# A change to a kernel

A Trainium2 kernel in raw Bass. Each change is traced through the code before it is run; then its result is given, and at the end why.

## The inputs

From the reference program:

~~~python
D_MODEL = 2048
BATCH = 1
SEQ = 256
DEPTH = 1
CTX_LEN = 256
GRID_W = 64
EPS = 1e-6
F32 = jnp.float32
S5_WIDTH = D_MODEL // 2
S5_GROUP = 16
S5_GROUPS = S5_WIDTH // S5_GROUP
S5_STATE = 64
SCAN_CHUNK = 128
LRU_WIDTH = D_MODEL // 2
LRU_HEADS = 16
LRU_BLOCK = LRU_WIDTH // LRU_HEADS
LRU_C = 8.0
CONV_W = 4
CONV_PAD_LO = (CONV_W - 1) // 2
CONV_PAD_HI = CONV_W - 1 - CONV_PAD_LO
N_KEYS = 128
N_EXPERTS = N_KEYS * N_KEYS
PEER_HEADS = 8
PEER_TOPK = 16
PEER_DKEY = 256
PEER_HALF = PEER_DKEY // 2
TOKEN_BLOCK = 128
IN_WIDTH = S5_WIDTH + 2 * LRU_WIDTH + 2 * D_MODEL
kernel_name = 'hybrid_s5_rglru_peer_dit'
~~~

The reference program's inputs, by name, type and shape:

~~~text
x: float32 [1, 256, 2048]
c: float32 [1, 2048]
ctx: float32 [1, 256, 2048]
c_ctx: float32 [2048]
w_ada: float32 [1, 2048, 12288]
b_ada: float32 [1, 12288]
g_norm1: float32 [1, 2048]
w_in: float32 [1, 2048, 7168]
s5_a_re: float32 [1, 2, 64, 64]
s5_a_im: float32 [1, 2, 64, 64]
s5_log_dt: float32 [1, 2, 64]
s5_b_re: float32 [1, 2, 64, 64, 16]
s5_b_im: float32 [1, 2, 64, 64, 16]
s5_c_re: float32 [1, 2, 64, 16, 64]
s5_c_im: float32 [1, 2, 64, 16, 64]
s5_d: float32 [1, 1024]
s5_w_glu: float32 [1, 1024, 1024]
lru_conv_w: float32 [1, 4, 1024]
lru_conv_b: float32 [1, 1024]
lru_lambda: float32 [1, 2, 1024]
lru_w_r: float32 [1, 2, 16, 64, 64]
lru_b_r: float32 [1, 2, 1024]
lru_w_i: float32 [1, 2, 16, 64, 64]
lru_b_i: float32 [1, 2, 1024]
w_proj_a: float32 [1, 1024, 2048]
w_proj_b: float32 [1, 1024, 2048]
w_out: float32 [1, 2048, 2048]
g_norm2: float32 [1, 2048]
peer_w_query: float32 [1, 2048, 2048]
peer_sub_keys: float32 [1, 2, 128, 128]
peer_u: float32 [1, 16384, 2048]
peer_v: float32 [1, 16384, 2048]
g_final: float32 [2048]
~~~

## The kernel

This version passes the check below. Parts that the changes do not touch are left out, as marked.

~~~python
from contextlib import ExitStack
import numpy as np
import concourse.bass as bass
from concourse import mybir
F32 = mybir.dt.float32
U32 = mybir.dt.uint32
ALU = mybir.AluOpType
ACT = mybir.ActivationFunctionType
AX = mybir.AxisListType
P = 128
D = 2048
T = 256
KD = D // P
W = D // 2
KW = W // P
# ... lines 16 to 20 left out
G, H, N, Q = 64, 16, 64, 8
NC = 2 * T // Q
NL = T // Q
GS = 4
# ... lines 25 to 31 stand in the diff
NV, NDIAG = 5, 6
EARLY_HEADS = 5
# ... lines 34 to 39 left out
def build(nc, t):
    ctx = ExitStack()
    with ctx:
        def sb(name, shape, dt=F32, stack=ctx):
            return stack.enter_context(nc.sbuf_tensor(name, shape, dt))[(slice(None),) * len(shape)]
        def sem(name):
            return ctx.enter_context(nc.semaphore(name))
        gates_dram = nc.dram_tensor("gates_dram", (2 * KD, P, T), F32, kind="Internal").ap()
        mods_dram = nc.dram_tensor("mods_dram", (2, 6 * D), F32, kind="Internal").ap()
        u_dram = nc.dram_tensor("u_dram", (KW, P, Q, NC), F32, kind="Internal").ap()
        y_dram = nc.dram_tensor("y_dram", (Q, H, G, NL), F32, kind="Internal").ap()
# ... lines 51 to 57 stand in the diff
        w_pb = t["w_proj_b"].rearrange("a (k p) n -> a p k n", p=P)[0]
        w_out = t["w_out"].rearrange("a (k p) n -> a p k n", p=P)[0]
        w_q = t["peer_w_query"].rearrange("a (k p) n -> a p k n", p=P)[0]
        acc_full, acc_free = sem("acc_full"), sem("acc_free")
        unit_done, ada_used = sem("unit_done"), sem("ada_used")
        fin_full, fin_used = sem("fin_full"), sem("fin_used")
        out_full, out_used = sem("out_full"), sem("out_used")
# ... lines 65 to 127 stand in the diff
        x = s if signal is None else signal
        count[id(x)] = count.get(id(x), 0) + 1
# ... lines 130 to 137 stand in the diff
        ps = st.enter_context(nc.psum_tensor("ps", [P, 8, 512], F32))[:, :, :]
        crow = sb("crow", [2 * KD, P])
        prow = sb("prow", [88, P])
        mrow = sb("mrow", [48, P])
# ... lines 142 to 152 stand in the diff
        lsm = sb("lsm", [P, 8, 16])
        sp8 = sb("sp8", [P, 16])
        bd = mT[:, 0:KW, :].rearrange("p t (x c) -> p t x c", x=2)
        bd2 = mT[:, KW:KD, :].rearrange("p t (x c) -> p t x c", x=2)
        yl = mT[:, 0:KW, :]
        zu = sb("zu", [P, 2, Q, NC])
        U = nT[:, :, 0:T].rearrange("p k (g c) -> p k g c", g=GS)
# ... lines 160 to 165 stand in the diff
        kzero = sb("kzero", [H, G, H])
        Cc = sb("Cc", [P, 2, G, H])
        Bb = sb("Bb", [P, 2, G, H])
        eb = sb("eb", [P, 2, G, 8])
        ea = sb("ea", [P, 2, G, 8])
        dT = sb("dT", [H, G])
        notfirst = sb("notfirst", [P, NC])
        big = sb("big", [P, 14656])
        xt = [big[:, i * D:(i + 1) * D] for i in range(4)]
# ... lines 175 to 177 left out
        btmp = big[:, 4 * D + 2320:4 * D + 2320 + 2 * G * H].rearrange("p (r g h) -> p r g h", r=2, g=G)
# ... lines 179 to 190 left out
        M = take(2 * 2 * GS * Q * H).rearrange("p (b r g n h) -> p b r g n h", b=2, r=2, g=GS, n=Q)
        Mt = take(GS * Q * H).rearrange("p (g n h) -> p g n h", g=GS, n=Q)
        PB = take(2 * GS * P).rearrange("p (r g s h) -> p r g s h", r=2, g=GS, s=Q)
        PBt = take(GS * P).rearrange("p (g s h) -> p g s h", g=GS, s=Q)
        PT = take(2 * 2 * GS * P).rearrange("p (b r g n) -> p b r g n", b=2, r=2, g=GS)
# ... lines 196 to 212 left out
        id0, id_ready = sem("id0"), sem("id_ready")
        x_in = [sem(f"x_in{i}") for i in range(4)]
        rows_in, s5_in, b_in = sem("rows_in"), sem("s5_in"), sem("b_in")
        bd_zero, bd_in = sem("bd_zero"), sem("bd_in")
        silu_sig, silu_done, tr_setup, cols_done = sem("silu_sig"), sem("silu_done"), sem("tr_setup"), sem("cols_done")
        tr_s5, s5cols = sem("tr_s5"), sem("s5cols")
# ... lines 219 to 230 stand in the diff
            sem("lru_done"))
        u_out, u_in, zu_free = sem("u_out"), sem("u_in"), sem("zu_free")
# ... lines 233 to 238 left out
        s5_setup, ssb_read = sem("s5_setup"), sem("ssb_read")
        k_copied, mi_done, rot_done = sem("k_copied"), sem("mi_done"), sem("rot_done")
        gg_done, yb_done, sg_done, ya_done, sgate_done = (sem("gg_done"), sem("yb_done"), sem("sg_done"),
# ... lines 242 to 252 stand in the diff
                sp.wait_ge(y_full, s - 1)
            kv = kst.rearrange("p g n h -> p g (n h)")
            for i in range(Q):
                sp.dma_start(Tz[i * H:(i + 1) * H, s % 2], kv[0:H, :, (Q - 1 - i) * H:(2 * Q - 1 - i) * H])\
                  .then_inc(t_in[s % 2], 16)
        @block.sync
        def _(sp):
            crow_v = crow[:, :]
            sp.dma_start(crow_v[0:KD], t["c"].rearrange("a (k p) -> (a k) p", p=P)).then_inc(rows_in, 16)
            sp.dma_start(crow_v[KD:2 * KD], t["c_ctx"].rearrange("(k p) -> k p", p=P)).then_inc(rows_in, 16)
            sp.dma_start(prow[0:32], t["lru_conv_w"].rearrange("a w (k p) -> (a w k) p", p=P)).then_inc(rows_in, 16)
            sp.dma_start(prow[32:40], t["lru_conv_b"].rearrange("a (k p) -> (a k) p", p=P)).then_inc(rows_in, 16)
            sp.dma_start(prow[40:56], t["lru_lambda"].rearrange("a d (k p) -> (a d k) p", p=P)).then_inc(rows_in, 16)
            sp.dma_start(prow[56:72], t["lru_b_r"].rearrange("a d (k p) -> (a d k) p", p=P)).then_inc(rows_in, 16)
# ... lines 267 to 278 stand in the diff
            link = stepper(pool, pool_s)
            pool.memset(ident[:], 0.0).then_inc(id0, 1)
            pool.wait_ge(id0, 1)
            pool.affine_select(out=ident[:], in_=ident[:], compare_op=ALU.not_equal, fill=1.0, base=0,
                               pattern=[[-1, P]], channel_multiplier=1).then_inc(id_ready, 1)
# ... lines 284 to 286 left out
            for d in range(2):
                src = t["s5_log_dt"][0, d:d + 1, :].to_broadcast([N, G])
                pool.dma_start(sm[d * N:(d + 1) * N, 0, :], src).then_inc(s5_in, 16)
            pool.dma_start(dnat, t["s5_d"].rearrange("a (g h) -> (a g) h", h=H)).then_inc(s5_in, 16)
            for r, name in enumerate(("s5_c_re", "s5_c_im")):
# ... lines 292 to 317 stand in the diff
                    pool.dma_start(U[s * H:(s + 1) * H, :, g, :], src).then_inc(u_in, 16)
            def build_pb(s):
                g = slice(s * GS, (s + 1) * GS)
                pr, pi = (pP[:, r, g, :].unsqueeze(3).to_broadcast([P, GS, Q, H]) for r in range(2))
# ... lines 322 to 338 left out
            def rotations(s):
# ... lines 340 to 352 left out
                for r in range(2):
                    ins = pool.tensor_tensor(Rt[:, r], notfirst[:].unsqueeze(1).to_broadcast([P, GS, NC]),
                                             sm[:, 11, g].unsqueeze(2).to_broadcast([P, GS, NC]), ALU.mult)
                    if r == 0:
                        link(ins)
                    else:
# ... lines 359 to 364 stand in the diff
            imaginary_product(1)
            for s in range(NSTAGE + 2):
                if 2 <= s < NSTAGE:
# ... lines 368 to 370 left out
                if s >= 2:
                    pool.wait_ge(ysb_done, s - 1)
                    r = s - 2
# ... lines 374 to 388 stand in the diff
                    pool.wait_ge(fin_used, 3 * (c - 1))
                for x in range(2):
                    pool.dma_start(sgate[:, c % 2, x].rearrange("p (k n) -> p k n", k=2),
                                   gates_dram[x * KD + 2 * c:x * KD + 2 * c + 2].rearrange("k p n -> p k n"))\
                        .then_inc(sgate_in[c % 2], 16)
        @block.scalar
        def _(act):
            link = stepper(act, act_s)
            for i in range(4):
                src = (t["ctx"] if i < 2 else t["x"])[0, (i % 2) * P:(i % 2 + 1) * P, :]
                act.dma_start(xt[i], src).then_inc(x_in[i], 16)
            act.wait_ge(rows_in, 16 * 7)
            act.activation(crow_sig, crow[:, :], ACT.Sigmoid).then_inc(silu_sig, 1)
            for i in range(4):
                act.wait_ge(x_in[i], 16)
                act.activation(sqt, xt[i], ACT.Square, accum_out=xss[:, i:i + 1]).then_inc(ss_done, 1)
# ... lines 405 to 408 left out
            act.activation(lsm[:, 1], lsm[:, 0], ACT.Exp, scale=-1.0).then_inc(lexp, 1)
            act.wait_ge(re_done, 1)
            act.activation(sm[:, 6, :], sm[:, 4, :], ACT.Tanh, scale=0.5).then_inc(tanh_done, 1)
            act.wait_ge(th_done, 1)
            act.activation(sm[:, 8, :], sm[:, 7, :], ACT.Sin).then_inc(sin_done, 1)
            act.activation(sm[:, 9, :], sm[:, 7, :], ACT.Sin, scale=0.5).then_inc(sin_done, 1)
            act.wait_ge(ms_done, 1)
            act.activation(xss[:, 4:8], xss[:, 4:8], ACT.Sqrt).then_inc(rstd_done, 1)
# ... lines 417 to 432 stand in the diff
                    act.wait_ge(lru_done, k - 2)
                for n in range(4):
# ... lines 435 to 442 left out
                for d in range(2):
                    act.wait_ge(et_done, 4 * k + d + 1)
                    act.activation(rt[:, b, d, :], rt[:, b, d, :], ACT.Tanh, scale=sp8[:, 8 * d + k:8 * d + k + 1])\
                        .then_inc(et_done, 1)
            def roots(k):
                act.wait_ge(q_ready, k + 1)
# ... lines 449 to 458 stand in the diff
                    act.activation(vraw[:, i % 2, T:2 * T].rearrange("p (w r) -> p w r", r=ROWS),
                                   ps[:, i % 2, T:2 * T].rearrange("p (r w) -> p w r", w=GRID_W), ACT.Copy)\
                        .then_inc(acc_free, 1)
                else:
                    k = i - KW
                    if k >= 2:
                        act.wait_ge(u_out, 16 * (k - 1))
                    act.activation(zu[:, k % 2], ps[:, i % 2, :].rearrange("p (c s) -> p s c", s=Q), ACT.Copy)\
                        .then_inc(acc_free, 1)
                if 1 <= i <= KW:
# ... lines 469 to 474 stand in the diff
                    act.wait_ge(s_full, s - 1)
                act.activation(PT[:, s % 2].rearrange("p r g n -> p r (g n)"), ps[:, 4:6, :], ACT.Copy)\
                    .then_inc(pt_done, 1)
            def evac_kst(s):
# ... lines 479 to 481 left out
                for x in range(2):
                    act.activation(kst[0:H, :, Q * x:Q * x + Q - 1, :],
                                   ps[0:H, 2 + x, 0:GS * (Q - 1) * H].rearrange("p (g n h) -> p g n h", g=GS, h=H),
                                   ACT.Copy).then_inc(k_copied, 1)
# ... lines 486 to 488 left out
            def evac_s(s):
# ... lines 490 to 494 left out
                act.activation(o_[0:N], v[0:N], ACT.Copy).then_inc(ssb_done, 1)
                for h_ in range(2):
                    c = slice(h_ * NL, (h_ + 1) * NL)
                    act.activation(o_[N:P, :, c], v[N:P, :, c][:, :, ::-1], ACT.Copy).then_inc(ssb_done, 1)
# ... lines 499 to 503 left out
                    .then_inc(ysb_done, 1)
            for k in range(KW):
# ... lines 506 to 532 stand in the diff
                for g in range(8):
                    act.dma_start(z5[g * H:(g + 1) * H, k], y_dram[:, :, k * 8 + g, :].rearrange("s h c -> h s c"))\
                        .then_inc(z5_in, 16)
            for s in range(NSTAGE + 2):
# ... lines 537 to 541 left out
                if s >= 2:
                    evac_y(s - 2)
# ... lines 544 to 555 stand in the diff
                act.wait_ge(acc_full, L0 + k + 1)
                if k >= 2:
                    act.wait_ge(ya_done, k - 1)
                act.activation(sg[:, k % 2], ps[:, k % 2, 0:T], ACT.Sigmoid).then_inc(acc_free, 1)
        @block.vector
        def _(v):
# ... lines 562 to 565 left out
            def step(ins):
                link_base[0] += 1
                ins.then_inc(dve, 1)
# ... lines 569 to 579 stand in the diff
            v.tensor_copy(scol[:, :, 0:2], ps[:, 2, 0:32].rearrange("p (j k) -> p k j", j=2)).then_inc(cols_done, 1)
            step(v.tensor_copy(pcol[:], ps[:, 2, 32:120]))
            step(v.tensor_copy(bcol[:], ps[:, 2, 128:176]))
# ... lines 583 to 604 left out
            s_ = lambda i: sm[:, i, :]
# ... lines 606 to 623 left out
            EM, R1, CM, CS, XR, XI, CR, CI, DEN = 10, 11, 12, 13, 14, 15, 16, 17, 18
# ... lines 625 to 646 left out
            def cmul(o_re, o_im, ar, ai, br, bi, t1, t2):
                step(tt(t1, ai, bi, ALU.mult))
                step(tt(t2, ar, bi, ALU.mult))
                step(tt(o_re, ar, br, ALU.mult))
# ... lines 651 to 667 stand in the diff
                step(v.tensor_copy(dst[:, 0, :, 1], base_re))
                step(v.tensor_copy(dst[:, 1, :, 1], base_im))
                for j in range(2, n):
                    cmul(dst[:, 0, :, j], dst[:, 1, :, j], dst[:, 0, :, j - 1], dst[:, 1, :, j - 1], base_re, base_im,
# ... lines 672 to 687 left out
            for i in range(3):
# ... lines 689 to 712 stand in the diff
                step(v.tensor_copy(pwq[N:P, r], pw[N:P, r, :, 1:Q + 1][:, :, ::-1]))
                step(v.tensor_copy(pP[0:N, r], pw[0:N, r, :, 0:Q][:, :, ::-1]))
                step(v.tensor_copy(pP[N:P, r], pw[N:P, r, :, 0:Q]))
            def conv(k):
                v.wait_ge(acc_free, V0 + k + 1)
                if k >= 4:
                    v.wait_ge(g_full, 4 * (k - 3))
                src, dst = vraw[:, k % 2], xc[:, k % 4]
# ... lines 721 to 723 left out
                for j in (0, 2, 3):
                    lo, hi = max(0, 1 - j), max(0, j - 1)
# ... lines 726 to 740 left out
            def scans(k):
# ... lines 742 to 751 left out
                tt(yl[:, k], rt[:, b, 0, T:2 * T], rt[:, b, 1, T:2 * T], ALU.add).then_inc(lru_done, 1)
                v.wait_ge(lru_done, k + 1)
            for i in range(KW + 3):
                if i < KW:
                    conv(i)
                if 2 <= i <= KW + 1:
# ... lines 758 to 763 stand in the diff
                c_r, c_i = (Cc[:, r, g, :].unsqueeze(2).to_broadcast([P, GS, Q, H]) for r in range(2))
# ... lines 765 to 771 left out
                tt(M[:, b, 1], M[:, b, 1], Mt, ALU.subtract).then_inc(m_done, 1)
# ... lines 773 to 828 left out
        def _(pe):
            pe.wait_ge(id_ready, 1)
            pe.wait_ge(silu_done, 1)
            pe.transpose(ps[:, 2, 0:32], crow[:], ident[0:32, 0:32]).then_inc(tr_setup, 1)
            pe.transpose(ps[:, 2, 32:120], prow[:], ident[0:88, 0:88]).then_inc(tr_setup, 1)
            pe.wait_ge(mrow_in, 16 * 2)
            pe.transpose(ps[:, 2, 128:176], mrow[:], ident[0:48, 0:48]).then_inc(tr_setup, 1)
# ... lines 836 to 838 left out
            pe.transpose(ps[0:H, 3, 2 * G:3 * G], dnat, ident[0:G, 0:G]).then_inc(tr_s5, 1)
            for r in range(2):
                for k in range(KW):
# ... lines 842 to 879 stand in the diff
                pe.wait_ge(s5_setup, 4)
                for g in range(G):
                    for r in range(2):
                        last = pe.matmul(ps[0:H, 4 + g // 32, (g % 32) * H:(g % 32 + 1) * H], Bb[:, r, g, :],
# ... lines 884 to 922 stand in the diff
            def s5_params(s):
# ... lines 924 to 930 left out
                for g in range(GS):
                    for r in range(2):
                        for x, part in ((1, slice(0, N)), (0, slice(N, P))):
                            last = pe.matmul(ps[0:H, 2 + x, g * nk:(g + 1) * nk], Bb[part, r, s * GS + g, :],
# ... lines 935 to 941 left out
                for r in range(2):
                    for g in range(GS):
                        last = pe.transpose(ps[:, 4 + r, g * P:(g + 1) * P], PB[:, r, g].rearrange("p s h -> p (s h)"),
                                            ident[:])
                last.then_inc(x_full, 1)
            def s5_states(s):
# ... lines 948 to 951 left out
                for r in range(2):
                    for g in range(GS):
                        last = pe.matmul(ps[:, 6, (r * GS + g) * NC:(r * GS + g + 1) * NC], PT[:, s % 2, r, g, :],
                                         U[:, s, g, :], start=True, stop=True)
                last.then_inc(s_full, 1)
            def s5_out(s):
# ... lines 958 to 963 left out
                for g in range(GS):
                    pe.matmul(out[g], Tz[:, b, g, :], U[:, s, g, NL:2 * NL], start=(g == 0), stop=False,
                              skip_group_check=True)
                    for r in range(2):
                        last = pe.matmul(out[g], M[:, b, r, g].rearrange("p n h -> p (n h)"), Hs[:, b, r, g, :],
                                         start=False, stop=(g == GS - 1 and r == 1), skip_group_check=True)
# ... lines 970 to 996 stand in the diff
                    for k in range(KW):
                        last = pe.matmul(ps[:, a % 2, 0:T], w[:, k, j * P:(j + 1) * P],
                                         z5[:, k].rearrange("p s c -> p (s c)"), start=(k == 0), stop=(k == KW - 1))
                    last.then_inc(acc_full, 1)
            pe.wait_ge(acc_free, L0 + KW)
            pe.wait_ge(ysb_done, NSTAGE)
            for c in range(D // COLS):
                if c >= 3:
                    pe.wait_ge(fin_used, 3 * (c - 2))
                if c == 0:
# ... lines 1007 to 1014 stand in the diff
                                             y[:, k], start=(k == 0), stop=(k == KW - 1))
                    last.then_inc(fin_full, 1)
def peer(nc, t, sem, w_ring, ident, mT, units, load_unit, unit, unit_done, out_full, out_used, q_full, q_used,
         mods_dram):
    first = len(units) - 2 * 2 * (D // COLS)
# ... lines 1020 to 1022 left out
    with ExitStack() as st:
        def sb(name, shape, dt=F32):
            return st.enter_context(nc.sbuf_tensor(name, shape, dt))[(slice(None),) * len(shape)]
        ps = st.enter_context(nc.psum_tensor("ps2", [P, 8, 512], F32))[:, :, :]
# ... lines 1027 to 1030 left out
        rows = sb("rows", [P, 4, D])
# ... lines 1032 to 1080 left out
        def _(sp):
# ... lines 1082 to 1094 left out
        def _(pool):
# ... lines 1096 to 1123 left out
        def _(act):
# ... lines 1125 to 1183 left out
        def _(v):
            n = [0]
            def step(ins):
                n[0] += 1
                ins.then_inc(dve3, 1)
                v.wait_ge(dve3, n[0])
# ... lines 1190 to 1257 left out
            def add_experts(i):
                v.wait_ge(v_used, (i + 1) * HEADS * K)
                acc = ps[:, 4 * i:4 * i + 4, :].rearrange("p c n -> p (c n)")
# ... lines 1261 to 1387 left out
~~~

## The check

Each version is built for the chip and then run in the instruction-level simulator with its race detector on. The run must end, and the outputs must be finite and agree with the reference within bounds. A version can fail by a data race, a semaphore race, a deadlock, NaN or inf, wrong values, a read of memory that it has not written, or a refusal by the build. The simulator fills memory that was never written with NaN and refuses most reads of bytes that still belong to an earlier tile. The race detector takes semaphore waits and drains, with what follows from them, as order. Queue order serves between TensorE's matmuls and transposes, except in the row-tile case below; on another engine it does not order a compute instruction's write after an earlier compute instruction's read, whatever the distance. It also counts as data races, when nothing orders them, two engines on one PSUM bank and 32-partition quadrant, reads included; two matmuls from different row tiles of one tiling mode into one bank and quadrant; and two Pool instructions in which different Q7 cores both read or both write the same 16 partitions, the cores being counted from each operand's start partition. A wait on an engine's compute instruction covers its earlier compute instructions. Most reads of SBUF or PSUM bytes last written under another tensor's name are refused, padding included.

## Change 1, to the kernel above

~~~diff
--- before.py
+++ after.py
@@ -25,7 +25,8 @@
 NSTAGE = G // GS
 NLAG = 2 * Q - 1
 COLS = 256
-ADA = 512
+FIRST_CHUNKS = (1, 0)
+LATE_CHUNKS = (2, 3, 4, 5)
 UK = 8
 RING = 5
 NKEYS, HEADS, TOPK = 128, 8, 16
@@ -51,7 +52,6 @@
         w_ring = sb("w_ring", [P, RING, UK, COLS])
         ident = sb("ident", [P, P])
         mT = sb("mT", [P, KD, T])
-        w_ada = t["w_ada"].rearrange("a (k p) n -> a p k n", p=P)[0]
         w_in = t["w_in"].rearrange("a (k p) n -> a p k n", p=P)[0]
         w_glu = t["s5_w_glu"].rearrange("a (k p) n -> a p k n", p=P)[0]
         w_pa = t["w_proj_a"].rearrange("a (k p) n -> a p k n", p=P)[0]
@@ -65,63 +65,79 @@
         q_full, q_used = sem("q_full"), sem("q_used")
         w_in_sem = [sem(f"w_landed{i}") for i in range(RING)]
         units = []
-        n_done = [0]
-        def plan_pair(w, c, s, count):
-            n_done[0] += 1
-            units.append((w[:, 0:UK, c * COLS:(c + 1) * COLS], unit_done, n_done[0]))
-            units.append((w[:, UK:KD, c * COLS:(c + 1) * COLS], s, count))
-        acc = 0
-        n_ada = [0]
-        def plan_ada(q, count):
-            for x in range(4):
-                src = w_ada[:, 4 * x:4 * x + 4, q * ADA:(q + 1) * ADA]
-                if x < 3:
-                    n_ada[0] += 1
-                    units.append((src, ada_used, n_ada[0]))
-                else:
-                    units.append((src, acc_full, count))
-        for q in range(8):
-            acc += 1
-            plan_ada(q, acc)
-        for first in (W // COLS, 0):
-            for c in range(W // COLS):
-                acc += 2
-                plan_pair(w_in, first + c, acc_full, acc)
+        freed_by, uses = [None] * RING, [0] * RING
+        def plan(src, slot, freed):
+            uses[slot] += 1
+            units.append((src, slot, freed_by[slot], uses[slot]))
+            freed_by[slot] = freed
+            return len(units) - 1
+        n_pairs, n_ada = [0], [0]
+        def plan_ada(chunk, k, slot):
+            n_ada[0] += 1
+            return plan(t["w_ada"][0, k * P:(k + 1) * P, chunk * D:(chunk + 1) * D], slot, (ada_used, n_ada[0]))
+        def first_half(w, c, slot):
+            n_pairs[0] += 1
+            return plan(w[:, 0:UK, c * COLS:(c + 1) * COLS], slot, (unit_done, n_pairs[0]))
+        def second_half(w, c, slot, s, count):
+            return plan(w[:, UK:KD, c * COLS:(c + 1) * COLS], slot, (s, count))
+        ada_at = [plan_ada(c, k, (KD * i + k) % RING) for i, c in enumerate(FIRST_CHUNKS) for k in range(KD)]
+        late = [(c, k) for c in LATE_CHUNKS for k in range(KD)]
+        wide = [W // COLS + c for c in range(W // COLS)] + list(range(W // COLS))
+        after_wide = [2 * W // COLS + c for c in range(W // COLS)] + [3 * W // COLS + s for s in range(NSTAGE)]
+        pairs = wide + after_wide
+        turn = (2, 0, 1)
+        pair_at = [[0, 0] for _ in pairs]
+        def plan_first(n, slot):
+            pair_at[n][0] = first_half(w_in, pairs[n], slot)
+        def plan_second(n, slot):
+            pair_at[n][1] = second_half(w_in, pairs[n], slot, acc_full, 2 * n + 2)
+        plan_first(0, turn[0])
+        plan_second(0, turn[1])
+        ada_at += [plan_ada(*late[x], 3 + x) for x in range(2)]
+        for n in range(len(wide)):
+            plan_first(n + 1, turn[(2 * n + 2) % 3])
+            ada_at += [plan_ada(*late[8 * n + x], 3 + x % 2) for x in range(2, 8)]
+            plan_second(n + 1, turn[(2 * n + 3) % 3])
+            if n + 1 < len(wide):
+                ada_at += [plan_ada(*late[8 * n + 8 + x], 3 + x) for x in range(2)]
+        n_slot = [2]
+        def next_slot():
+            n_slot[0] = (n_slot[0] + 1) % RING
+            return (n_slot[0] + RING - 1) % RING
+        for n in range(len(wide) + 1, len(pairs)):
+            plan_first(n, next_slot())
+            plan_second(n, next_slot())
+        glu_at = []
+        acc = 2 * len(pairs)
         for c in range(W // COLS):
             acc += 2
-            plan_pair(w_in, 2 * W // COLS + c, acc_full, acc)
-        for s in range(NSTAGE):
-            acc += 2
-            plan_pair(w_in, 3 * W // COLS + s, acc_full, acc)
-            acc += 2
-            plan_ada(8 + s, acc - 1)
-        for c in range(W // COLS):
-            acc += 2
-            units.append((w_glu[:, :, c * COLS:(c + 1) * COLS], acc_full, acc))
+            glu_at.append(plan(w_glu[:, :, c * COLS:(c + 1) * COLS], next_slot(), (acc_full, acc)))
         NFIN = D // COLS
+        fin_at = []
         for c in range(NFIN):
-            units.append((w_pa[:, :, c * COLS:(c + 1) * COLS], fin_full, 2 * c + 1))
-            units.append((w_pb[:, :, c * COLS:(c + 1) * COLS], fin_full, 2 * c + 2))
-        for c in range(NFIN):
-            plan_pair(w_out, c, out_full, c + 1)
-        for c in range(NFIN):
-            plan_pair(w_q, c, q_full, c + 1)
+            for x, w in enumerate((w_pa, w_pb)):
+                fin_at.append(plan(w[:, :, c * COLS:(c + 1) * COLS], next_slot(), (fin_full, 2 * c + 1 + x)))
+        for w, s in ((w_out, out_full), (w_q, q_full)):
+            for c in range(NFIN):
+                first_half(w, c, next_slot())
+                second_half(w, c, next_slot(), s, c + 1)
         def load_unit(eng, u):
-            if u >= RING:
-                eng.wait_ge(units[u - RING][1], units[u - RING][2])
-            slot = w_ring[:, u % RING]
-            if units[u][0].shape[1] == 4:
-                slot = ada_view(slot)
-            eng.dma_start(slot, units[u][0]).then_inc(w_in_sem[u % RING], 16)
+            src, slot, freed, _ = units[u]
+            if freed is not None:
+                eng.wait_ge(freed[0], freed[1])
+            dst = w_ring[:, slot]
+            if len(src.shape) == 2:
+                dst = row_view(dst)
+            eng.dma_start(dst, src).then_inc(w_in_sem[slot], 16)
         def unit(pe, u):
-            pe.wait_ge(w_in_sem[u % RING], 16 * (u // RING + 1))
-            return w_ring[:, u % RING]
-        mixer(nc, t, ctx, sem, w_ring, ident, mT, units, load_unit, unit, acc_full, acc_free, unit_done,
-              ada_used, fin_full, fin_used, mods_dram, u_dram, y_dram, gates_dram)
+            pe.wait_ge(w_in_sem[units[u][1]], 16 * units[u][3])
+            return w_ring[:, units[u][1]]
+        mixer(nc, t, ctx, sem, w_ring, ident, mT, units, load_unit, unit, (ada_at, pair_at, glu_at, fin_at),
+              acc_full, acc_free, unit_done, ada_used, fin_full, fin_used, mods_dram, u_dram, y_dram, gates_dram)
         peer(nc, t, sem, w_ring, ident, mT, units, load_unit, unit, unit_done,
              out_full, out_used, q_full, q_used, mods_dram)
-def ada_view(slot):
-    return slot.rearrange("p k n -> p (k n)").rearrange("p (k n) -> p k n", n=ADA)
+def row_view(slot):
+    return slot.rearrange("p k n -> p (k n)")
 def stepper(eng, s):
     count = {}
     def link(ins, signal=None):
@@ -130,8 +146,9 @@
         ins.then_inc(x, 1)
         eng.wait_ge(x, count[id(x)])
     return link
-def mixer(nc, t, ctx, sem, w_ring, ident, mT, units, load_unit, unit, acc_full, acc_free, unit_done,
+def mixer(nc, t, ctx, sem, w_ring, ident, mT, units, load_unit, unit, places, acc_full, acc_free, unit_done,
           ada_used, fin_full, fin_used, mods_dram, u_dram, y_dram, gates_dram):
+    ada_at, pair_at, glu_at, fin_at = places
     with ExitStack() as st:
         def sb(name, shape, dt=F32):
             return st.enter_context(nc.sbuf_tensor(name, shape, dt))[(slice(None),) * len(shape)]
@@ -142,11 +159,9 @@
         scol = sb("scol", [P, KD, 32])
         pcol = sb("pcol", [P, 88])
         bcol = sb("bcol", [P, 48])
-        mcol = sb("mcol", [P, 2, KD, 2])
-        sel = sb("sel", [P, 2])
+        mcol = sb("mcol", [P, 2, 4, 4, 2])
         nscale = sb("nscale", [P, 2, KD])
         nshift = sb("nshift", [P, 2, KD])
-        modst = sb("modst", [1, 2, ADA])
         crow_sig = sb("crow_sig", [2 * KD, P])
         nT = sb("nT", [P, KD, 2 * T])
         xss = sb("xss", [P, 8])
@@ -160,6 +175,7 @@
         sqt = nT.rearrange("p k n -> p (k n)")[:, 0:D]
         part = zu.rearrange("p b s c -> p b (s c)")
         gst = sb("gst", [P, 2, 2, T])
+        mod_rows = gst.rearrange("p b x n -> p b (x n)")
         sm = sb("sm", [P, 20, G])
         pP = sb("pP", [P, 2, G, Q])
         pwq = sb("pwq", [P, 2, G, Q])
@@ -219,12 +235,13 @@
         ss_done, ms_done, rstd_done, xn_done = sem("ss_done"), sem("ms_done"), sem("rstd_done"), sem("xn_done")
         dt_done, re_done, tanh_done, th_done, sin_done = (sem("dt_done"), sem("re_done"), sem("tanh_done"),
                                                            sem("th_done"), sem("sin_done"))
-        sel_ready, sel_done = sem("sel_ready"), sem("sel_done")
+        mod_free, sel_done, nt_raw = sem("mod_free"), sem("sel_done"), sem("nt_raw")
         bb_ready, kz_full, kz_done = sem("bb_ready"), sem("kz_full"), sem("kz_done")
         gst_out, sgate_in = [sem("gst_out0"), sem("gst_out1")], [sem("sgate_in0"), sem("sgate_in1")]
         gt_done = sem("gt_done")
         labs, lexp, sp_done = sem("labs"), sem("lexp"), sem("sp_done")
-        mods_out, mrow_in, mcol_tr, norm_ready = sem("mods_out"), sem("mrow_in"), sem("mcol_tr"), sem("norm_ready")
+        mods_out = [sem("mods_out0"), sem("mods_out1")]
+        mrow_in, norm_ready, scol_zero = sem("mrow_in"), sem("norm_ready"), sem("scol_zero")
         nt_tr, nt_ctx, nt_lat = sem("nt_tr"), sem("nt_ctx"), sem("nt_lat")
         conv_done, g_full, g_sig, et_done, q_ready, sq_done, lru_done = (
             sem("conv_done"), sem("g_full"), sem("g_sig"), sem("et_done"), sem("q_ready"), sem("sq_done"),
@@ -242,11 +259,12 @@
                                                           sem("ya_done"), sem("sgate_done"))
         dve, act_s, pool_s = sem("dve_step"), sem("act_step"), sem("pool_step")
         block = st.enter_context(nc.Block())
-        A0, V0, U0, G0 = 0, 8, 16, 24
+        V0, U0, G0 = 0, 8, 16
         S0 = G0 + KW
-        L0 = S0 + 4 * NSTAGE
-        STAGE_UNITS = 4 * 8 + 2 * (8 + 4)
-        NUNITS_HERE = STAGE_UNITS + 6 * NSTAGE + 4 + 2 * (D // COLS)
+        L0 = S0 + 2 * NSTAGE
+        STAGE_UNITS = pair_at[S0 // 2][0]
+        NUNITS_HERE = fin_at[-1] + 1
+        NFIRST, NLATE = len(FIRST_CHUNKS), len(LATE_CHUNKS)
         def toeplitz(sp, s):
             sp.wait_ge(k_copied, 3 * s + 3)
             if s >= 2:
@@ -267,12 +285,10 @@
             sp.dma_start(prow[72:88], t["lru_b_i"].rearrange("a d (k p) -> (a d k) p", p=P)).then_inc(rows_in, 16)
             sp.dma_start(mrow[0:32], t["b_ada"][0, 0:2 * D].rearrange("(k p) -> k p", p=P)).then_inc(mrow_in, 16)
             sp.dma_start(mrow[32:48], t["g_norm1"].rearrange("a (k p) -> (a k) p", p=P)).then_inc(mrow_in, 16)
-            for u in range(len(units)):
-                if u == NUNITS_HERE + RING:
-                    break
-                s, x = divmod(u - STAGE_UNITS, 6)
-                if x == 5 and 1 <= s <= NSTAGE:
-                    toeplitz(sp, s - 1)
+            for u in range(NUNITS_HERE + RING):
+                s, x = divmod(u - STAGE_UNITS, 2)
+                if x == 1 and 3 <= s < NSTAGE + 3:
+                    toeplitz(sp, s - 3)
                 load_unit(sp, u)
         @block.gpsimd
         def _(pool):
@@ -292,26 +308,32 @@
                 for d in range(2):
                     pool.dma_start(cnat[:, r, :, d * N:(d + 1) * N],
                                    t[name][0, d].rearrange("(k g) h n -> (g h) k n", g=8)).then_inc(s5_in, 16)
-            for r, name in enumerate(("s5_b_re", "s5_b_im")):
-                for d in range(2):
-                    pool.dma_start(Bb[d * N:(d + 1) * N, r], t[name][0, d].rearrange("g n h -> n g h"))\
-                        .then_inc(b_in, 16)
             pool.memset(mT[:], 0.0).then_inc(bd_zero, 1)
             pool.wait_ge(bd_zero, 1)
+            pool.wait_ge(ada_used, NFIRST * KD - 6)
             for d, dst in enumerate((bd, bd2)):
                 for x, name in enumerate(("lru_w_r", "lru_w_i")):
                     src = t[name][0, d].rearrange("(k e) i j -> e i k j", e=2)
                     for e in range(2):
                         pool.dma_start(dst[e * 64:(e + 1) * 64, :, x, e * 64:(e + 1) * 64], src[e])\
                             .then_inc(bd_in, 16)
-            def store_mods(s):
-                pool.wait_ge(acc_free, S0 + 4 * s + 4)
-                pool.dma_start(mods_dram[0:1, (8 + s) * ADA:(9 + s) * ADA], modst[0:1, s % 2]).then_inc(mods_out, 16)
-                pool.wait_ge(mods_out, 16 * (s + 1))
+            for r, name in enumerate(("s5_b_re", "s5_b_im")):
+                for d in range(2):
+                    pool.dma_start(Bb[d * N:(d + 1) * N, r], t[name][0, d].rearrange("g n h -> n g h"))\
+                        .then_inc(b_in, 16)
+            def store_mods(q):
+                pool.wait_ge(mod_free, NFIRST + q + 1)
+                rows = mod_rows[0:P:32, q % 2]
+                at = LATE_CHUNKS[q] * D
+                pool.dma_start(mods_dram[0, at:at + D].rearrange("(j n) -> j n", j=4), rows).then_inc(mods_out[q % 2], 16)
+            store_mods(0)
             for k in range(KW):
+                if k % 4 == 0:
+                    store_mods(1 + k // 4)
                 pool.wait_ge(acc_free, U0 + k + 1)
                 pool.dma_start(u_dram[k], zu[:, k % 2]).then_inc(u_out, 16)
                 pool.wait_ge(u_out, 16 * (k + 1))
+            store_mods(3)
             for s in range(Q):
                 for g in range(GS):
                     src = u_dram[:, :, s, :].rearrange("k (a b h) c -> b h (k a) c", h=H, b=GS)[g]
@@ -359,6 +381,7 @@
                         ins.then_inc(rot_done, 1)
                         pool.wait_ge(rot_done, s + 1)
             pool.wait_ge(s5_setup, 4)
+            pool.wait_ge(bb_ready, 2)
             pool.wait_ge(lru_done, KW)
             build_pb(0)
             imaginary_product(0)
@@ -374,15 +397,14 @@
                     pool.dma_start(y_dram[:, :, r * GS:(r + 1) * GS, :].rearrange("s h g c -> (s h) g c"),
                                    ysb[:, r % 2]).then_inc(y_out[r % 2], 16)
                 if s < NSTAGE:
-                    pool.wait_ge(acc_free, S0 + 4 * s + 2)
+                    pool.wait_ge(acc_free, S0 + 2 * s + 2)
                     pool.dma_start(gates_dram[2 * s:2 * s + 2].rearrange("k p n -> p k n"), gst[:, s % 2])\
                         .then_inc(gst_out[s % 2], 16)
-                if 1 <= s <= NSTAGE:
-                    store_mods(s - 1)
                 if s + 1 < NSTAGE:
                     build_pb(s + 1)
             for i in range(2):
                 pool.wait_ge(gst_out[i], 16 * NSTAGE // 2)
+                pool.wait_ge(mods_out[i], 16 * NLATE // 2)
             pool.wait_ge(acc_free, L0)
             for c in range(D // COLS):
                 if c >= 2:
@@ -417,16 +439,24 @@
             act.wait_ge(rstd_done, 1)
             for i in range(4):
                 act.activation(xt[i], xt[i], ACT.Copy, scale=xss[:, 4 + i:5 + i]).then_inc(xn_done, 1)
-            for q in range(8):
-                act.wait_ge(acc_full, A0 + q + 1)
-                if q >= 2:
-                    act.wait_ge(sel_done, q - 1)
-                act.activation(part[:, q % 2], ps[:, (A0 + q) % 2, :], ACT.Copy).then_inc(acc_free, 1)
-            act.wait_ge(norm_ready, 1)
+            def first_rows(q):
+                act.wait_ge(ada_used, KD * (q + 1))
+                act.activation(part[:, q], ps[:, q, :], ACT.Copy).then_inc(mod_free, 1)
+            first_rows(0)
             for k in range(KD):
                 act.wait_ge(nt_tr, k + 1)
-                act.activation(nT[:, k, 0:T], ps[:, 2 + k % 2, 0:T], ACT.Identity, scale=nscale[:, 1, k:k + 1],
+                act.activation(nT[:, k, :], ps[:, 2 + k % 4, :], ACT.Copy).then_inc(nt_raw, 1)
+            first_rows(1)
+            act.wait_ge(norm_ready, 1)
+            act.wait_ge(nt_raw, KD)
+            for k in range(KD):
+                act.activation(nT[:, k, 0:T], nT[:, k, 0:T], ACT.Identity, scale=nscale[:, 1, k:k + 1],
                                bias=nshift[:, 1, k:k + 1]).then_inc(nt_ctx, 1)
+            def late_rows(q):
+                act.wait_ge(ada_used, KD * (NFIRST + q + 1))
+                if q >= 2:
+                    act.wait_ge(mods_out[q % 2], 16 * (q // 2))
+                act.activation(mod_rows[:, q % 2], ps[:, 6 + q % 2, :], ACT.Copy).then_inc(mod_free, 1)
             def gates(k):
                 b = k % 3
                 if k >= 3:
@@ -449,10 +479,10 @@
                 for d in range(2):
                     act.activation(rt[:, k % 3, d, :], rt[:, k % 3, d, :], ACT.Sqrt).then_inc(sq_done, 1)
             for i in range(2 * KW):
+                if i and i % 4 == 0:
+                    late_rows(i // 4 - 1)
                 act.wait_ge(acc_full, V0 + i + 1)
                 if i < KW:
-                    if i == 0:
-                        act.wait_ge(nt_tr, KD)
                     if i >= 2:
                         act.wait_ge(conv_done, i - 1)
                     link(act.activation(vraw[:, i % 2, 0:T], ps[:, i % 2, 0:T], ACT.Copy))
@@ -469,6 +499,7 @@
                     gates(i - 1)
                 if 2 <= i <= KW + 1:
                     roots(i - 2)
+            late_rows(NLATE - 1)
             def evac_pt(s):
                 act.wait_ge(x_full, s + 1)
                 if s >= 2:
@@ -506,27 +537,17 @@
                 act.wait_ge(acc_full, G0 + k + 1)
                 if k >= 2:
                     act.wait_ge(yb_done, k - 1)
+                else:
+                    act.wait_ge(mods_out[k], 16 * NLATE // 2)
                 act.activation(gst[:, k % 2, 0], ps[:, k % 2, 0:T], ACT.Gelu_apprx_tanh).then_inc(acc_free, 1)
             def gate(s, j):
-                a = S0 + 4 * s + j
+                a = S0 + 2 * s + j
                 act.wait_ge(acc_full, a + 1)
                 if s == 0:
                     act.wait_ge(yb_done, KW)
                 if s >= 2:
                     act.wait_ge(gst_out[s % 2], 16 * (s // 2))
                 act.activation(gst[:, s % 2, j], ps[:, a % 2, 0:T], ACT.Sigmoid).then_inc(acc_free, 1)
-            def mod_parts(s):
-                a = S0 + 4 * s + 2
-                act.wait_ge(acc_full, a + 1)
-                if s == 0:
-                    act.wait_ge(u_out, 16 * KW)
-                act.activation(part[:, s % 2], ps[:, a % 2, :], ACT.Copy).then_inc(acc_free, 1)
-            def mod_sums(s):
-                a = S0 + 4 * s + 3
-                act.wait_ge(acc_full, a + 1)
-                if s >= 2:
-                    act.wait_ge(mods_out, 16 * (s - 1))
-                act.activation(modst[0:1, s % 2], ps[0:1, a % 2, :], ACT.Copy).then_inc(acc_free, 1)
             def load_z5(k):
                 for i in range(2):
                     act.wait_ge(y_out[i], 16 * (k + 1))
@@ -544,12 +565,8 @@
                 if s < NSTAGE:
                     evac_kst(s)
                     evac_pt(s)
-                if s < NSTAGE:
-                    mod_parts(s)
                 if 1 <= s <= NSTAGE:
                     evac_s(s - 1)
-                if s < NSTAGE:
-                    mod_sums(s)
             load_z5(KW - 1)
             act.wait_ge(h_done, NSTAGE * 4)
             for k in range(KW):
@@ -569,11 +586,8 @@
                 v.wait_ge(dve, link_base[0])
             tt, tsc, stt = v.tensor_tensor, v.tensor_scalar, v.scalar_tensor_tensor
             step(v.memset(notfirst[:, 0:1], 0.0))
-            v.memset(scol[:], 0.0).then_inc(sel_ready, 1)
-            v.wait_ge(id_ready, 1)
-            v.tensor_reduce(sel[:], ident.rearrange("p (g c) -> p c g", g=4)[:, 0:2, :], AX.X, ALU.add)\
-                .then_inc(sel_ready, 1)
-            v.wait_ge(sel_ready, 2)
+            v.memset(scol[:], 0.0).then_inc(scol_zero, 1)
+            v.wait_ge(scol_zero, 1)
             v.wait_ge(silu_sig, 1)
             tt(crow[:], crow[:], crow_sig, ALU.mult).then_inc(silu_done, 1)
             v.wait_ge(tr_setup, 3)
@@ -651,17 +665,6 @@
                 step(tt(o_im, ai, br, ALU.mult))
                 step(tt(o_re, o_re, t1, ALU.subtract))
                 step(tt(o_im, o_im, t2, ALU.add))
-            v.wait_ge(b_in, 16 * 4)
-            cr, ci = (s_(x).unsqueeze(2).to_broadcast([P, G, H]) for x in (CR, CI))
-            step(tt(btmp[:, 0], ci, Bb[:, 1], ALU.mult))
-            step(tt(btmp[:, 1], ci, Bb[:, 0], ALU.mult))
-            step(tt(Bb[:, 0], cr, Bb[:, 0], ALU.mult))
-            step(tt(Bb[:, 1], cr, Bb[:, 1], ALU.mult))
-            tt(Bb[:, 0], Bb[:, 0], btmp[:, 0], ALU.subtract).then_inc(bb_ready, 1)
-            tt(Bb[:, 1], Bb[:, 1], btmp[:, 1], ALU.add).then_inc(bb_ready, 1)
-            step(tt(kzero[:], ident[0:H, 0:H].unsqueeze(1).to_broadcast([H, G, H]),
-                    dT[:].unsqueeze(2).to_broadcast([H, G, H]), ALU.mult))
-            v.wait_ge(bb_ready, 2)
             def chain(dst, n, base_re, base_im):
                 step(v.memset(dst[:, 0, :, 0:1], 1.0))
                 step(v.memset(dst[:, 1, :, 0:1], 0.0))
@@ -689,24 +692,21 @@
                 square(nr, ni, er, ei)
                 er, ei, nr, ni = nr, ni, er, ei
             chain(ea, 8, er, ei)
-            for b in range(2):
-                v.wait_ge(kz_full, b + 1)
-                kz = kzero[:, b * 32:(b + 1) * 32, :].rearrange("p g h -> p (g h)")
-                tt(kz, kz, ps[0:H, 4 + b, :], ALU.add).then_inc(kz_done, 1)
-            v.wait_ge(kz_done, 2)
-            v.wait_ge(sel_done, 8)
-            step(v.tensor_copy(mcol.rearrange("p m k r -> p (m k r)"), ps[:, 7, 0:4 * KD]))
+            by_rows = lambda x: x.rearrange("p (j i) -> p i j", i=4)
+            v.wait_ge(sel_done, 1)
+            step(v.tensor_copy(mcol[:, 0].rearrange("p i j r -> p (i j r)"), ps[:, 7, 0:2 * KD]))
             for x in range(2):
-                step(tt(nshift[:, x], mcol[:, 0, :, x], bcol[:, 0:16], ALU.add))
-                step(tt(nscale[:, x], mcol[:, 1, :, x], bcol[:, 16:32], ALU.add))
+                step(tt(by_rows(nscale[:, x]), mcol[:, 0, :, :, x], by_rows(bcol[:, 16:32]), ALU.add))
                 step(tsc(nscale[:, x], nscale[:, x], 1.0, None, ALU.add))
-                if x == 0:
-                    step(tt(nscale[:, x], nscale[:, x], bcol[:, 32:48], ALU.mult))
-                else:
-                    tt(nscale[:, x], nscale[:, x], bcol[:, 32:48], ALU.mult).then_inc(norm_ready, 1)
+                step(tt(nscale[:, x], nscale[:, x], bcol[:, 32:48], ALU.mult))
+            v.wait_ge(sel_done, 2)
+            step(v.tensor_copy(mcol[:, 1].rearrange("p i j r -> p (i j r)"), ps[:, 6, 0:2 * KD]))
+            step(tt(by_rows(nshift[:, 0]), mcol[:, 1, :, :, 0], by_rows(bcol[:, 0:16]), ALU.add))
+            tt(by_rows(nshift[:, 1]), mcol[:, 1, :, :, 1], by_rows(bcol[:, 0:16]), ALU.add).then_inc(norm_ready, 1)
+            v.wait_ge(norm_ready, 1)
+            v.wait_ge(nt_raw, KD)
             for k in range(KD):
-                v.wait_ge(nt_tr, k + 1)
-                tsc(nT[:, k, T:2 * T], ps[:, 4 + k % 2, 0:T], nscale[:, 0, k:k + 1], nshift[:, 0, k:k + 1],
+                tsc(nT[:, k, T:2 * T], nT[:, k, T:2 * T], nscale[:, 0, k:k + 1], nshift[:, 0, k:k + 1],
                     ALU.mult, ALU.add).then_inc(nt_lat, 1)
             for r in range(2):
                 step(v.tensor_copy(pwq[0:N, r], pw[0:N, r, :, 1:Q + 1]))
@@ -758,6 +758,22 @@
                     q_of(i - 2)
                 if i >= 3:
                     scans(i - 3)
+            v.wait_ge(b_in, 16 * 4)
+            cr, ci = (s_(x).unsqueeze(2).to_broadcast([P, G, H]) for x in (CR, CI))
+            step(tt(btmp[:, 0], ci, Bb[:, 1], ALU.mult))
+            step(tt(btmp[:, 1], ci, Bb[:, 0], ALU.mult))
+            step(tt(Bb[:, 0], cr, Bb[:, 0], ALU.mult))
+            step(tt(Bb[:, 1], cr, Bb[:, 1], ALU.mult))
+            tt(Bb[:, 0], Bb[:, 0], btmp[:, 0], ALU.subtract).then_inc(bb_ready, 1)
+            tt(Bb[:, 1], Bb[:, 1], btmp[:, 1], ALU.add).then_inc(bb_ready, 1)
+            step(tt(kzero[:], ident[0:H, 0:H].unsqueeze(1).to_broadcast([H, G, H]),
+                    dT[:].unsqueeze(2).to_broadcast([H, G, H]), ALU.mult))
+            v.wait_ge(bb_ready, 2)
+            for b in range(2):
+                v.wait_ge(kz_full, b + 1)
+                kz = kzero[:, b * 32:(b + 1) * 32, :].rearrange("p g h -> p (g h)")
+                tt(kz, kz, ps[0:H, 4 + b, :], ALU.add).then_inc(kz_done, 1)
+            v.wait_ge(kz_done, 2)
             def build_m(s):
                 b, g = s % 2, slice(s * GS, (s + 1) * GS)
                 pr, pi = (pwq[:, r, g, :].unsqueeze(3).to_broadcast([P, GS, Q, H]) for r in range(2))
@@ -842,38 +858,46 @@
                     last = pe.transpose(ps[:, 4 + 2 * r + k // 4, (k % 4) * P:(k % 4 + 1) * P], cnat[:, r, k], ident[:])
             last.then_inc(tr_s5, 1)
             pe.wait_ge(cols_done, 1)
-            n = [0]
             def free(a):
                 if a >= 2:
                     pe.wait_ge(acc_free, a - 1)
-            def mods(a):
-                free(a)
-                for x in range(4):
-                    w = ada_view(unit(pe, n[0]))
-                    n[0] += 1
-                    for j in range(4):
-                        last = pe.matmul(ps[32 * j:32 * j + 32, a % 2, :], scol[:, 4 * x + j, :], w[:, j, :],
-                                         start=(x == 0), stop=(x == 3))
-                    last.then_inc(ada_used if x < 3 else acc_full, 1)
+            ada_n = [0]
+            def ada_unit(bank):
+                k = ada_n[0] % KD
+                w = row_view(unit(pe, ada_at[ada_n[0]]))
+                ada_n[0] += 1
+                for j in range(4):
+                    last = pe.matmul(ps[32 * j:32 * j + 32, bank, :], scol[:, k, :], w[:, j * 512:(j + 1) * 512],
+                                     start=(k == 0), stop=(k == KD - 1))
+                last.then_inc(ada_used, 1)
+            def late_units():
+                q, k = divmod(ada_n[0] - NFIRST * KD, KD)
+                if k == 0 and q >= 2:
+                    pe.wait_ge(mod_free, NFIRST + q - 1)
+                ada_unit(6 + q % 2)
             def mod_columns(q):
-                pe.wait_ge(acc_free, A0 + q + 1)
-                if q == 0:
-                    pe.wait_ge(s5_setup, 4)
+                pe.wait_ge(mod_free, q + 1)
                 for i in range(4):
-                    c = 2 * (4 * q + i)
-                    last = pe.matmul(ps[:, 7, c:c + 2], part[:, q % 2, i * P:(i + 1) * P], sel[:], start=True, stop=True)
+                    last = pe.matmul(ps[:, 7 - q, 8 * i:8 * i + 8].rearrange("p (j r) -> p j r", j=4),
+                                     part[:, q, i * P:(i + 1) * P],
+                                     ident.rearrange("p (j c) -> p j c", j=4)[:, :, 0:2], start=True, stop=True)
                 last.then_inc(sel_done, 1)
-            def columns(a, lo, hi):
-                w = [unit(pe, n[0]), unit(pe, n[0] + 1)]
-                n[0] += 2
+            def columns(a, lo, hi, beside=None):
+                w = [unit(pe, u) for u in pair_at[a // 2]]
                 for j in range(2):
                     free(a + j)
                     for k in range(KD):
+                        if a + j == 0:
+                            pe.wait_ge(nt_ctx, k + 1)
+                            pe.wait_ge(nt_lat, k + 1)
                         last = pe.matmul(ps[:, (a + j) % 2, 0:hi - lo], w[k // UK][:, k % UK, j * P:(j + 1) * P],
                                          nT[:, k, lo:hi], start=(k == 0), stop=(k == KD - 1))
                         if j == 1 and k == UK - 1:
                             last.then_inc(unit_done, 1)
-                    last.then_inc(acc_full, 1)
+                        elif k == KD - 1:
+                            last.then_inc(acc_full, 1)
+                        if beside is not None and k % 4 == 3:
+                            beside()
                     yield
             def lag_zero():
                 pe.wait_ge(bb_ready, 2)
@@ -884,39 +908,36 @@
                                          Cc[:, r, g, :], start=(r == 0), stop=(r == 1))
                     if g % 32 == 31:
                         last.then_inc(kz_full, 1)
-            for q in range(8):
-                mods(A0 + q)
-                if q == 5:
-                    lag_zero()
-                if q >= 1:
-                    mod_columns(q - 1)
-            mod_columns(7)
+            for k in range(KD):
+                ada_unit(0)
             pe.wait_ge(xn_done, 4)
-            pe.wait_ge(norm_ready, 1)
-            pe.wait_ge(kz_done, 2)
+            pe.wait_ge(s5_setup, 4)
             for k in range(KD):
-                if k >= 2:
-                    pe.wait_ge(nt_ctx, k - 1)
-                    pe.wait_ge(nt_lat, k - 1)
+                if k >= 4:
+                    pe.wait_ge(nt_raw, k - 3)
                 for i in range(4):
-                    last = pe.transpose(ps[:, 2 + 2 * (i // 2) + k % 2, (i % 2) * P:(i % 2 + 1) * P], xt[i][:, k * P:(k + 1) * P], ident[:])
+                    last = pe.transpose(ps[:, 2 + k % 4, i * P:(i + 1) * P], xt[i][:, k * P:(k + 1) * P], ident[:])
                 last.then_inc(nt_tr, 1)
-            pe.wait_ge(nt_ctx, KD)
-            pe.wait_ge(nt_lat, KD)
-            pe.wait_ge(bd_in, 16 * 8)
+            mod_columns(0)
+            for k in range(KD):
+                ada_unit(1)
+            mod_columns(1)
             def gates(k):
                 pe.wait_ge(conv_done, k + 1)
                 if k >= 1:
                     pe.wait_ge(g_sig, 4 * k)
+                else:
+                    pe.wait_ge(bd_in, 16 * 8)
                 for i in range(4):
                     pe.matmul(ps[:, 2 + i, :], (bd, bd2)[i // 2][:, k, i % 2, :], xc[:, k % 4], start=True, stop=True)\
                         .then_inc(g_full, 1)
             i = 0
             for c in range(2 * KW // 2):
-                for _ in columns(V0 + 2 * c, 0, 2 * T):
+                for _ in columns(V0 + 2 * c, 0, 2 * T, late_units):
                     if 1 <= i <= KW:
                         gates(i - 1)
                     i += 1
+            lag_zero()
             for c in range(KW // 2):
                 for _ in columns(G0 + 2 * c, T, 2 * T):
                     pass
@@ -970,27 +991,19 @@
                 last.then_inc(y_full, 1)
             for s in range(NSTAGE + 2):
                 if s < NSTAGE:
-                    two = columns(S0 + 4 * s, T, 2 * T)
+                    two = columns(S0 + 2 * s, T, 2 * T)
                     next(two)
                     if s >= 2:
                         s5_out(s - 2)
                     next(two)
                     s5_params(s)
-                    mods(S0 + 4 * s + 2)
                 else:
                     s5_out(s - 2)
                 if 1 <= s <= NSTAGE:
                     s5_states(s - 1)
-                if s < NSTAGE:
-                    a = S0 + 4 * s + 3
-                    free(a)
-                    pe.wait_ge(acc_free, a)
-                    pe.matmul(ps[0:1, a % 2, :], sel[:, 0:1], part[:, s % 2], start=True, stop=True)\
-                        .then_inc(acc_full, 1)
             pe.wait_ge(z5_in, 16 * 8 * KW)
             for c in range(KW // 2):
-                w = unit(pe, n[0])
-                n[0] += 1
+                w = unit(pe, glu_at[c])
                 for j in range(2):
                     a = L0 + 2 * c + j
                     free(a)
@@ -1007,8 +1020,7 @@
                     pe.wait_ge(ya_done, KW)
                     pe.wait_ge(yb_done, KW + 1)
                 for x, y in enumerate((ya, yb)):
-                    w = unit(pe, n[0])
-                    n[0] += 1
+                    w = unit(pe, fin_at[2 * c + x])
                     for j in range(2):
                         for k in range(KW):
                             last = pe.matmul(ps[:, 2 + 2 * (c % 3) + x, j * T:(j + 1) * T], w[:, k, j * P:(j + 1) * P],
~~~

### Trace

1. Hunks in order.
- Constants: ADA goes; FIRST_CHUNKS (1,0) and LATE_CHUNKS (2..5) arrive.
- Planner: each unit carries slot, freeing wait and use count. Ada units become [128,2048] rows.
- Buffers: `mcol` is reshaped; `sel` and `modst` go; `mod_rows` aliases `gst`.
- Semaphores: `mod_free`, `nt_raw`, `scol_zero`, two `mods_out`.
- Offsets: V0=0, U0=8, G0=16, S0=24, L0=56. `toeplitz` moves.
- Pool: Bb loads go later, a wait on ada_used 26 appears, `store_mods` is rewritten.
- ACT: raw nT copies then in-place affine; `first_rows`, `late_rows`.
- Vector: Bb scaling and kzero move behind the scans; nscale/nshift use a new layout; nT is scaled in place.
- PE: `ada_unit`, `late_units`, `mod_columns` in banks 7/6, transposes in banks 2..5, `lag_zero` after the wide columns.

2. Can the ring deadlock? The first 32 ada units use slots 0..31 mod 5, ending 27→2, 28→3, 29→4, 30→0, 31→1. Pair 0 takes slots 2 and 0, late 0/1 take 3/4, the first half of pair 1 takes slot 1 (freed by ada 31). Late 2..7 alternate 3,4, each freed by the late unit two before. Pair 1's second half takes slot 2, freed by unit_done 1. PE needs only pair 0 and late units until then, and late 7 needs late 5 consumed, at j=1,k=7. No cycle.

3. Middle trip: pair 2 takes slots 0 (acc_full 2) and 1 (unit_done 2); pair 3 takes 2 (acc_full 4) and 0 (unit_done 3). Last: n=7 plans pair 8 in slots 0 and 1 and late 58..63. `next_slot` from 2 gives 2,3,4,0,1; slot 2 was freed by pair 7's second half at acc_full 16. Later units are consumed in load order. `uses[slot]` supplies `16 * units[u][3]`.

4. Counts: 8 wide + 4 + 16 = 28 pairs, acc_full 56 = L0; `2 * n + 2` matches two columns per pair. In `columns`, k==7,j==1 raises unit_done and k==15 raises acc_full. `beside` runs 4 times per column, 16 columns give 64 = 4·16 late units. Peer's `first = len(units) - 32` equals fin_at[-1]+1, since everything is appended sequentially.

5. `toeplitz(s-3)` comes before load STAGE_UNITS+2s+1. The preceding first half of pair s needs a slot freed by the second half of pair s-3, finished in stage s-3. PE wants Tz for s-3 at stage s-1, whose pair is already loaded. For s=18, unit 36 of the stage region needs acc_full 56, raised in stage 15. ACT's next `evac_kst` depends on nothing later than that. It moves.

6. Is the column extraction right? `ident...[:, :, 0:2]` selects rows 32j+r of `part`; result at 8i+2j+r is column j*512+i*128+m, so block 4j+i. `by_rows` splits "(j i)" into i,j, and mcol is i,j,r: agreement. q=0 is chunk 1 (scale, bcol 16:32), q=1 is chunk 0 (shift). r=0 is c, r=1 is c_ctx; ctx uses nscale[:,1] on columns 0:T, where xt[0..1] land. Values hold. The out and rhs are both [P,4,2].

7. Accumulation bits: ada matmuls write 32-partition quadrants with start at k==0, each clearing its own quadrant only, as the Trainium skill's page "PSUM — Partial Sum Buffer" states for bank and quadrant. Interleaved columns sit in banks 0/1 and gates in 2..5, so no start clears another open group.

8. Bank reuse: bank 0 is read by `first_rows(0)`; PE waits mod_free 1 in mod_columns(0) before column 0. Bank 1 likewise with mod_free 2. Bank 6 holds mod_columns(1), read by Vector; the first late unit comes after the wait nt_lat 4, raised after that copy. Bank 7 follows. For q=2 PE waits mod_free 3, q=3 mod_free 4: late_rows(0) and (1).

9. Could late rows hang? ACT runs them at i=4,8,12 and at the end. late_rows(2) wants ada_used 80 (columns 8..11) and mods_out[0] 16, from store_mods(0), which needs mod_free 3. Pool issues store 1 before u k=0, needing mod_free 4 at ACT i=8. Store 2 before k=4 needs mod_free 5 at i=12; ACT by then needed only u_out 32, from k=0,1. store 3 needs mod_free 6 after the loop; ACT's last u wait is 96, from k≤5. No cycle.

10. `mod_rows` overwrite: q=2,3 wait the parity's 16; Gelu for k=0,1 waits 32, so the DMA has read. One DMA per semaphore is in flight. The source `[0:P:32]` steps partitions only in its leading dim, the dimension the DMA page allows. Rows 0,32,64,96 carry c, 512 columns each, matching "(j n)".

11. nT: sqt's old writes are behind ms_done. PE waits nt_raw k-3 before reusing a bank. ACT and Vector both wait nt_raw 16 before in-place scaling, and on disjoint halves. Column 0 waits nt_ctx and nt_lat k+1 up to 16. `part` in zu is dead before ACT writes zu at i=8, since acc_full there follows mod_columns.

12. The removed kz_done and norm_ready waits on PE. Banks 2/3 held setup transposes; now `pe.wait_ge(s5_setup, 4)` and xn_done 4 stand before rewriting them. The pcol and bcol reads precede Vector's later signals; the bank-3 readers and s5_setup's incrementers are left out, so that cover is only partly visible.

13. lag_zero in banks 4/5 after gates(7): it waits bb_ready 2, raised after all scans, which need ACT's gate reads. No cycle: scans need nothing after column 15. kz reads of banks 4/5 precede s5_params(0): a G column's acc_free depends on ACT's yb_done wait, whose Vector producer sits after kz if in printed order (left out).

14. Moved Bb scaling: bd loads wait ada_used 26, reachable once transposes finish, and b_in follows. Pool waits bb_ready before using Bb-dependent regions. CR and CI (sm slots 16,17) are now read after `chain` and the squarings; whether those left-out lines use the slots as scratch is not shown. btmp likewise sits in `big`; LRU users are finished by then, and Pool's PB/M work waits bb_ready 2.

15. Weighing: nothing printed fails. Residual risks are the hidden scratch slots against CR/CI (wrong values), the bank-3 readers, and hidden stage waits that the dropped mod_sums accumulators may have covered. The riskiest new access is the late-unit write of bank 6 beside Vector's mcol copy, closed by `pe.wait_ge(nt_lat, k + 1)`. The forecast is a pass.

Verdict before the run: it passes the check (chance of passing: 77 in 100).

### Result

The version passed the check.

## Why change 1 passed

A near version failed with a data race:

~~~text
PsumBankConflict: PSUM bank conflict (core 0): PE WRITE(ps) and the earlier DVE READ(ps) both use PSUM bank 7, partitions 0-31, and nothing orders them: the earlier instruction is DVE instruction #225 and engine PE is only synchronized with DVE instructions through #49.
Prior Instruction I-2497 : DVE TensorCopy wait:S[sel_done]>=1 out=[dt.float32@mcol_set:[[64, 128], [1, 32]]] in=[dt.float32@ps_set+3584:[[4096, 128], [1, 32]]]  update:S[dve_step]++1
[cut]
~~~

From that version to this one:

~~~diff
--- before.py
+++ after.py
@@ -701,5 +701,5 @@
                 step(tt(nscale[:, x], nscale[:, x], bcol[:, 32:48], ALU.mult))
             v.wait_ge(sel_done, 2)
-            step(v.tensor_copy(mcol[:, 1].rearrange("p i j r -> p (i j r)"), ps[:, 7, 2 * KD:4 * KD]))
+            step(v.tensor_copy(mcol[:, 1].rearrange("p i j r -> p (i j r)"), ps[:, 6, 0:2 * KD]))
             step(tt(by_rows(nshift[:, 0]), mcol[:, 1, :, :, 0], by_rows(bcol[:, 0:16]), ALU.add))
             tt(by_rows(nshift[:, 1]), mcol[:, 1, :, :, 1], by_rows(bcol[:, 0:16]), ALU.add).then_inc(norm_ready, 1)
@@ -879,6 +879,5 @@
                 pe.wait_ge(mod_free, q + 1)
                 for i in range(4):
-                    c = 2 * KD * q + 8 * i
-                    last = pe.matmul(ps[:, 7, c:c + 8].rearrange("p (j r) -> p j r", j=4),
+                    last = pe.matmul(ps[:, 7 - q, 8 * i:8 * i + 8].rearrange("p (j r) -> p j r", j=4),
                                      part[:, q, i * P:(i + 1) * P],
                                      ident.rearrange("p (j c) -> p j c", j=4)[:, :, 0:2], start=True, stop=True)
~~~

The fragile place is the handover of the two modulation column sets. `mod_columns(0)` raises `sel_done` to 1 and Vector copies 32 columns from bank 7. PE then needs only `ada_unit(1)` and `pe.wait_ge(mod_free, q + 1)`, which ACT raises, before `mod_columns(1)`; no wait there covers Vector's copy.

The passing code makes that order unnecessary: `ps[:, 7 - q, ...]` sends q=1 to bank 6, read back by `ps[:, 6, 0:2 * KD]`. In the near version q=1 wrote columns 32 to 63 of bank 7. Its message names Vector's copy of `ps_set+3584` (7·512, bank 7) after `sel_done>=1`, and PE synchronized with DVE only through #49 against #225. The PE instruction is cut; `mod_columns(1)` is the likely one. Disjoint columns do not help: the PSUM skill page puts a collision at bank × quadrant, and the message applies that rule.

Later writes to both banks are ordered. The first late unit enters bank 6 at k=3 of column 0, after `pe.wait_ge(nt_lat, k + 1)` reaches 4, and Vector raises `nt_lat` only after both copies. Late units reach bank 7 from column 4. The former kernel copied bank 7 once, after `sel_done` 8, when all of its column matmuls were done.

On a chip. No chip run of this version is shown, and a pass in the simulator leaves that open.

The trace in hindsight. The forecast was right.

Step 8 came closest. It closed bank 6 against the first late unit with `nt_lat` 4, but left bank 7 at "Bank 7 follows" and never set `mod_columns(1)` beside Vector's first copy, the pair that the split banks keep apart. Step 6 checked the layout of the two results, not their overlap in time. The riskiest access named in step 15 is a real one, though not the one where the near version broke.

Steps 12, 13 and 14 rested in part on left-out lines; the pass settles for the simulator their doubts over the bank 3 readers, the kz reads and the scratch use of CR and CI.

To carry over. When one batch of PE results with a single read at the end is split into two with a read between, check the second batch's writes against the first read by PSUM bank and quadrant, not by column, and look for a PE wait on the reader or a separate bank.
